# A change to a kernel

A Trainium2 kernel in Tile. Each change is traced through the code before it is run; then its result is given, and at the end why.

## The inputs

From the reference program:

~~~python
D_MODEL = 1024
BATCH = 1
SEQ = 512
DEPTH = 1
D_MIX = D_MODEL
HEAD_DIM = 64
ATTN_HEADS = (D_MIX // 2) // HEAD_DIM
ATTN_DIM = ATTN_HEADS * HEAD_DIM
CONV_DIM = D_MIX - ATTN_DIM
CONV_K = 3
IDX_HEADS = 8
IDX_DIM = 64
IDX_SCALE = (IDX_DIM ** -0.5) * (IDX_HEADS ** -0.5)
TOPK_KEYS_MAX = 256
QUERY_BLOCK = 128
ROPE_THETA = 500000.0
ROPE_DIM = HEAD_DIM // 4
N_EXPERTS = 64
TOP_K_EXPERTS = 8
EXPERT_DIM = 256
SHARED_DIM = 256
ROUTED_SCALE = 2.5
DISPATCH_BLOCK = 128
EPS = 1e-6
IN_SPLITS = (CONV_DIM, CONV_DIM, CONV_DIM, ATTN_DIM, ATTN_DIM, ATTN_DIM,
             IDX_HEADS * IDX_DIM, IDX_DIM, IDX_HEADS)
IN_COLS = sum(IN_SPLITS)
DEPTH_2 = 2
CHUNK = 64
Q_BLOCK = 128
N_MIXERS = 2
N_A = (DEPTH_2 + 1) // 2
N_B = DEPTH_2 // 2
MLA_HEADS = 8
MLA_NOPE = 128
MLA_ROPE = 64
MLA_V = 128
MLA_Q_RANK = 384
MLA_KV_RANK = 256
MLA_IN = MLA_Q_RANK + MLA_KV_RANK + MLA_ROPE
ROPE_THETA_2 = 10000.0
DIFF_HEADS = 8
DIFF_HEAD_DIM = 64
DIFF_V = 2 * DIFF_HEAD_DIM
def setup_inputs(seed=0):
    out = dict(first_inputs(seed))
    for name, value in second_inputs(seed + 1).items():
        if name != "x":
            out[name + "_2"] = value
    return out
def setup_inputs(seed=0):
    import zlib
    import numpy as np
    out = dict(_drawn_inputs(seed))
    spreads = {}
    factors = {'q_norm_g': 8.0,
     'k_norm_g': 8.0,
     'kidx_norm_g': 5.12,
     'mla_g_q_2': 8.0,
     'mla_g_kv_2': 8.0,
     'diff_lam_k1_2': 2.908,
     'diff_lam_q2_2': 56.472,
     'diff_lam_k2_2': 200.0,
     'diff_g_sub_2': 70.75}
    for name, (base, spread) in spreads.items():
        noise = np.random.default_rng([zlib.crc32(name.encode()), seed]).standard_normal(out[name].shape)
        drawn = base * np.exp(spread * noise) if base else spread * noise
        out[name] = __import__('jax').numpy.asarray(drawn.astype(out[name].dtype))
    for name, factor in factors.items():
        out[name] = (out[name] * factor).astype(out[name].dtype)
    return out
~~~

## The kernel

This version passes the check below. Parts that the changes do not touch are left out, as marked.

~~~python
import math
from contextlib import ExitStack, contextmanager
import numpy as np
import concourse.bass as bass
import concourse.tile as tile
from concourse import mybir
from concourse.bass import IndirectOffsetOnAxis
from concourse._compat import with_exitstack
F32 = mybir.dt.float32
F32R = mybir.dt.float32r
BF16 = mybir.dt.bfloat16
I32 = mybir.dt.int32
# ... lines 13 to 19 left out
NT = 4
# ... lines 21 to 60 left out
class _Stream:
    def __init__(self, k, jobs, raw=4, ahead=1):
        self.k, self.jobs = k, jobs
        self.raw, self.ahead = raw, ahead
        self.nd = self.ns = self.ng = 0
# ... lines 66 to 118 left out
    def get(self, joint=False):
        i = self.ng
        self.ng += 1
# ... lines 122 to 156 left out
class _K:
# ... lines 158 to 170 left out
    def slot(self, dt=F32, name="s", shape=None):
        t = self.heap.tile([128, 2048], dt, name=name, tag="h")
        return t
    def ps(self):
        return self.psum.tile([128, 512], F32, name="b", tag="b")
    def sm(self, shape, name, dt=F32, bufs=None):
        return self.small.tile(shape, dt, name=name, bufs=bufs)
# ... lines 178 to 180 left out
    def phase(self):
        with self.tc.tile_pool(name="const", bufs=1) as self.const, self.tc.tile_pool(name="small", bufs=2) as self.small:
# ... lines 183 to 193 left out
        mm(ps, s[0], m[1], start=start, stop=False)
        mm(ps, s[1], m[0], start=False, stop=False)
        mm(ps, s[0], m[0], start=False, stop=stop)
# ... lines 197 to 229 left out
        ps = self.ps()
# ... lines 231 to 242 left out
    def proj(self, hT, nk, tiles, n=512, hook=None, w=None):
        ps = [self.ps() for _ in range(NT)]
# ... lines 245 to 294 left out
        w, ps = self.head.pop(0)
# ... lines 296 to 396 left out
    def heads_T(self, dst, ps, g=None, scale=None):
# ... lines 398 to 675 left out
        ps = self.proj(hT, 8, (0, 4), hook=ada_feed)
# ... lines 677 to 904 left out
    def moe_consts(self):
        nc, V, a, P = self.nc, self.nc.vector, self.a, self.outer
# ... lines 907 to 909 left out
        self.iota_b = P.tile([128, 256], BF16, name="iota_b")
        V.tensor_copy(self.iota_b, io)
        pi = P.tile([128, 1], I32, name="pidi")
        nc.gpsimd.iota(pi, pattern=[[0, 1]], base=0, channel_multiplier=1)
        self.pid = P.tile([128, 1], F32, name="pid")
        V.tensor_copy(self.pid, pi)
        self.before = P.tile([128, 128], BF16, name="before")
        V.tensor_scalar(self.before, self.iota_b[:, :128], self.pid, None, OP.is_gt)
        self.ident_b = P.tile([128, 128], BF16, name="ident_b")
        V.tensor_copy(self.ident_b, self.ident)
        self.ones = P.tile([128, 128], BF16, name="ones")
        V.memset(self.ones, 1.0)
        self.rb = P.tile([128, NE], F32, name="rb")
        self.row(self.rb, a["router_bias"], 0, NE)
        self.tie = P.tile([NE, NE + 1], F32, name="tie")
        tf = tmp[:NE, 384:384 + NE + 1]
        V.tensor_copy(tf[:, :NE], self.iota_b[:NE, :NE])
        V.tensor_copy(tf[:, NE:], self.pid[:NE])
        V.tensor_scalar(self.tie, tf, -1.0, float(FIX), OP.mult, OP.add)
        V.tensor_scalar(self.tie, self.tie, 0.0, float(1 << 17), OP.max, OP.mult)
        V.scalar_tensor_tensor(self.tie, tf, -1.0, self.tie, op0=OP.mult, op1=OP.add)
        V.tensor_scalar(self.tie, self.tie, float(NE - 1), None, OP.add)
        self.evb = P.tile([NE, 2], BF16, name="evb")
        V.tensor_copy(self.evb, self.pid[:NE].to_broadcast([NE, 2]))
        self.slot_row = P.tile([128, 1], F32, name="slot_row")
        V.tensor_scalar(self.slot_row, self.pid, float(S), None, OP.add)
        self.idc = P.tile([128, NT, 3], BF16, name="idc")
        V.tensor_copy(self.idc[:, :, 0], self.pid.to_broadcast([128, NT]))
        for tt in range(NT):
            V.memset(self.idc[:, tt, 1:2], float(tt * 128))
        V.memset(self.idc[:, :, 2:3], 1.0)
        self.acc = self.dram.tile([S + CAP, D], F32, name="acc")
    def moe_pads(self):
        nc, V = self.nc, self.nc.vector
        z = self.t2k()
        V.memset(z, 0.0)
        for i in range(2):
            nc.sync.dma_start(out=self.acc[S:, i * 512:i * 512 + 512], in_=z)
    def moe_cols(self, hT, i, q, ks=range(8)):
        w, n, ps = self.head[i]
        for kc in ks:
            xH, xL = hT(kc)
            self.mm3(ps[:n, q], (w[0][:, kc], w[1][:, kc]), (xH[:, q], xL[:, q]), kc == 0, kc == 7)
    def moe_block(self, hT, h2d, x1d):
        nc, V, a, st = self.nc, self.nc.vector, self.a, self.st
        st.raw, st.ahead = MOE_RAW, 0
        late = slice(256, 512)
        self.moe_cols(hT, 0, late)
        units = self.moe_units()
        blocks = [(ranks, b, rows) for ranks, nb in units for b, rows in enumerate(nb)]
        NB = len(blocks)
        iota_b, pid, before, ident_b, ones = self.iota_b, self.pid, self.before, self.ident_b, self.ones
        rb, tie, evb, slot_row, idc = self.rb, self.tie, self.evb, self.slot_row, self.idc
        ms = self.slot(F32, "ms")
        dummy = self.sm([128, 1], "dummy", bufs=1)
        nc.scalar.activation(dummy, pid, AF.Sigmoid)
        rt = self.t2k()[:NE]
        nc.scalar.activation(rt, self.head[0][2][:NE], AF.Copy)
        st.pump(st.ns)
        st.more()
        acc = self.acc
        Mb = self.const.tile([128, NT, NE], BF16, name="Mb")
        Mp = self.const.tile([128, NT, NE], BF16, name="Mp")
        pos = self.const.tile([128, NT, NE], F32, name="pos")
        pos_b = self.const.tile([128, NT, NE], BF16, name="pos_b")
        g = self.const.tile([128, NT, NE], F32, name="g")
        vals = self.const.tile([128, NT, NE, 3], BF16, name="vals")
        perm_b = self.const.tile([NE, NE], BF16, name="perm_b")
        perm_r = self.const.tile([NE, NE], F32R, name="perm_r")
        self.perm = self.const.tile([1, NE], I32, name="perm")
        ig = self.const.tile([128, NB], I32, name="ig")
        isc = self.const.tile([128, NB], I32, name="isc")
        isc2 = self.const.tile([64, NB], I32, name="isc2")
        gt = self.const.tile([128, NB], F32, name="gt")
        def pack(v, g, tmp):
            rest = g
            for i in range(3):
                V.tensor_copy(v[:, :, :, i], rest)
                if i < 2:
                    r2 = tmp[i]
                    V.tensor_tensor(out=r2, in0=rest, in1=v[:, :, :, i], op=OP.subtract)
                    rest = r2
        def tables(c, ig, is_):
            n = c.shape[1]
            tk = self.sm([128, 8], "tk")[:, :n]
            nv = self.sm([128, 8], "nv")[:, :n]
            V.tensor_tensor(out=tk, in0=c[:, :, 0], in1=c[:, :, 1], op=OP.add)
            V.tensor_scalar(nv, c[:, :, 2], -1.0, 1.0, OP.mult, OP.add)
            V.scalar_tensor_tensor(ig, nv, 4096.0, tk, op0=OP.mult, op1=OP.add)
            V.scalar_tensor_tensor(is_, nv, slot_row, tk, op0=OP.mult, op1=OP.add)
        def gates(c, gt):
            V.tensor_tensor(out=gt, in0=c[:, :, 2], in1=c[:, :, 1], op=OP.add)
            V.tensor_tensor(out=gt, in0=gt, in1=c[:, :, 0], op=OP.add)
        cuts = [0, 2, 4] + list(range(8, NB, 8)) + [NB]
        pend = {}
        masks = {}
# ... lines 1006 to 1012 stand in the diff
                                in0=iota_b[:, None, b * 128:b * 128 + w].to_broadcast([128, NT, w]),
                                in1=pos_b[:, :, r + m:r + m + 1].to_broadcast([128, NT, w]), op=OP.is_equal)
        def cut(i):
            return max(c for c in cuts if c <= i), min(c for c in cuts if c > i)
        def table_step(i):
            lo, hi = cut(i)
            if i == lo:
                pend[0] = self.ps()
            if i not in masks:
                table_mask(i)
# ... lines 1023 to 1029 stand in the diff
                c = self.sm([128, 8, 3], "tc")
# ... lines 1031 to 1037 stand in the diff
            P = masks.pop(i)
            ranks = blocks[i][0]
            r, n = ranks[0], len(ranks)
            o = 32 + (i - lo) * 6
            for tt in range(NT):
                nc.tensor.matmul(ps[:, o:o + 3 * n], P[:, tt], vals[:, tt, r:r + n].rearrange("p n c -> p (n c)"),
                                 start=tt == 0, stop=tt == NT - 1)
        def gate_end(i, ps):
            lo, hi = cut(i)
            n = hi - lo
            c = self.sm([128, 8, 3], "tg")
            src = ps[:, 32:80].rearrange("p (n c) -> p n c", c=6)
            V.tensor_copy(c[:64, :n], src[:64, :n, 0:3])
            x = lo
            while x < hi:
                y = x
                while y < hi and len(blocks[y][0]) == len(blocks[x][0]):
                    y += 1
                s = 3 * (len(blocks[x][0]) - 1)
                V.tensor_copy(c[64:, x - lo:y - lo], src[64:, x - lo:y - lo, s:s + 3])
                x = y
            gates(c[:, :n], gt[:, lo:hi])
        nt = [0]
        def table_upto(n):
            while nt[0] < min(n, NB):
                table_step(nt[0])
                nt[0] += 1
        def gather(x, idx):
            nc.gpsimd.indirect_dma_start(out=x, out_offset=None, in_=h2d,
                                         in_offset=IndirectOffsetOnAxis(ap=idx, axis=0),
                                         bounds_check=S - 1, oob_is_err=False)
        def scatter(o, idx):
            nc.gpsimd.indirect_dma_start(out=acc, out_offset=IndirectOffsetOnAxis(ap=idx, axis=0),
                                         in_=o, in_offset=None, compute_op=OP.add)
        xg = self.tok_tiles("xg")
        ng = [0]
        def gather_upto(n):
            while ng[0] < min(n, NB):
                i = ng[0]
                table_upto(min(c for c in cuts if c > i))
                ranks, _, rows = blocks[i]
                rows += 64 * (len(ranks) - 1)
                gather(xg(i % 4)[:rows], ig[:rows, i:i + 1])
                ng[0] += 1
        te = lambda x: x.rearrange("p (t e) -> p t e", e=NE)
        def route():
            yield 1
            pst = self.ps()
            for tt in range(NT):
                self.tr(pst[:, tt * NE:tt * NE + NE], rt[:, tt * 128:tt * 128 + 128])
            sc, bz, wk, _ = [te(ms[:, i * 256:i * 256 + 256]) for i in range(4)]
            nc.scalar.activation(sc, te(pst[:, :NT * NE]), AF.Sigmoid)
            V.tensor_tensor(out=bz, in0=sc, in1=rb[:, None, :].to_broadcast([128, NT, NE]), op=OP.add)
            m8 = [self.sm([128, 8], "m8", bufs=4) for _ in range(NT)]
            for tt in range(NT):
                V.max(m8[tt], bz[:, tt])
            for tt in range(NT):
                V.match_replace(wk[:, tt], m8[tt], bz[:, tt], -3e38)
            V.tensor_tensor(out=Mb, in0=wk, in1=bz, op=OP.not_equal)
            yield 2
            psc, psm = self.ps(), self.ps()
            for tt in range(NT):
                nc.tensor.matmul(psc[:NE, 0:NE], ones[:, :NE], Mb[:, tt], start=tt == 0, stop=tt == NT - 1)
            for tt in range(NT):
                nc.tensor.matmul(psc[:NE, NE:NE + 2], Mb[:, tt], ones[:, 0:2], start=tt == 0, stop=tt == NT - 1)
            for tt in range(NT):
                nc.tensor.matmul(psm[:NE, tt * 128:tt * 128 + 128], Mb[:, tt], ident_b, start=True, stop=True)
            key = ms[:NE, 1536:1536 + NE + 1]
            V.scalar_tensor_tensor(key, psc[:NE, 0:NE + 1], float(NE), tie, op0=OP.mult, op1=OP.add)
            cm = ms[:NE, 1664:1664 + NE]
            V.tensor_scalar(cm, key[:, :NE], key[:, NE:], None, OP.is_gt)
            rank = self.sm([NE, 1], "rank", bufs=1)
            V.tensor_reduce(rank, cm, AX.X, OP.add)
            V.tensor_scalar(perm_b, iota_b[:NE, :NE], rank, None, OP.is_equal)
            MT = ms[:NE, 1280:1536].bitcast(BF16)
            nc.scalar.activation(MT, psm[:NE], AF.Copy)
            yield 1
            psp = self.ps()
            for tt in range(NT):
                nc.tensor.matmul(psp[:, tt * NE:tt * NE + NE], MT[:, tt * 128:tt * 128 + 128], perm_b,
                                 start=True, stop=True)
            V.tensor_copy(Mp, te(psp[:, :256]))
            psn = self.ps()
            nc.tensor.matmul(psn[:2, 0:NE], evb, perm_b, start=True, stop=True)
            V.tensor_copy(self.perm, psn[0:1, 0:NE])
            st.order = True
            yield 1
            psp = self.ps()
            for tt in range(NT):
                o = psp[:, tt * NE:tt * NE + NE]
                for t2 in range(tt + 1):
                    nc.tensor.matmul(o, before if t2 == tt else ones, Mp[:, t2], start=t2 == 0, stop=t2 == tt)
# ... lines 1130 to 1140 stand in the diff
            s4 = self.sm([128, NT], "gs", bufs=1)
            V.tensor_reduce(s4, gu, AX.X, OP.add)
            r4 = self.sm([128, NT], "gr", bufs=1)
            V.reciprocal(r4, s4)
            for tt in range(NT):
                V.tensor_scalar(gu[:, tt], gu[:, tt], r4[:, tt:tt + 1], 2.5, OP.mult, OP.mult)
            yield 2
            psg = self.ps()
            for tt in range(NT):
                self.tr(psg[:NE, tt * 128:tt * 128 + 128], gu[:, tt])
            gT = self.slot(F32R, "gt")[:NE]
            self.split(gT[:, 0:512], gT[:, 512:1024], psg[:NE])
            yield 1
            psg = self.ps()
            for tt in range(NT):
                for i in range(2):
                    nc.tensor.matmul(psg[:, tt * NE:tt * NE + NE], gT[:, i * 512 + tt * 128:i * 512 + tt * 128 + 128],
# ... lines 1158 to 1170 stand in the diff
                    self.moe_cols(hT, i, late, ks)
                    yield
            _, (_, _, g0), (_, _, g1), (_, _, u0) = self.head
            t = self.slot(F32R, "sht")
            sT = lambda f: (t[:, f * 512:f * 512 + 512], t[:, 1024 + f * 512:1536 + f * 512])
            def act(f, pg, pu):
                sg = self.t2k()
                nc.scalar.activation(sg, pg, AF.Silu)
                V.tensor_tensor(out=sg, in0=sg, in1=pu, op=OP.mult)
                self.split(*sT(f), sg)
            act(0, g0, u0)
            wH, wL = st.get()
            u1 = self.ps()
            for kc in range(8):
                self.mm3(u1, (wH[:, kc], wL[:, kc]), hT(kc), kc == 0, kc == 7)
                if kc % 2:
                    yield
            act(1, g1, u1)
            self.shT = sT
        def shared_down():
            wH, wL = st.get()
            sT = self.shT
            sh = self.slot(F32, "sh")
            for tt in range(NT):
                q = slice(tt * 128, tt * 128 + 128)
                o = sh[:, (tt % 2) * 1024:(tt % 2) * 1024 + 1024]
                for n in range(2):
                    ps = self.ps()
                    c = slice(n * 512, n * 512 + 512)
                    for f in range(2):
                        H, L = sT(f)
                        self.mm3(ps, (H[:, q], L[:, q]), (wH[:, f, c], wL[:, f, c]), f == 0, f == 1)
                    (nc.scalar.copy if n else V.tensor_copy)(o[:, c], ps)
                    if n:
                        nc.scalar.dma_start(out=acc[tt * 128:tt * 128 + 128], in_=o)
                    yield
        for i in range(NT):
            nc.gpsimd.memset(xg(i), 0.0)
        work = shared()
        for j, n in enumerate(route()):
            st.pump(st.ns)
            if j in MORE:
                st.more()
            for _ in range(n):
                next(work, None)
        for _ in work:
            pass
        def xpose(x):
            t = self.slot(F32R, "xet")
            xv = x.rearrange("p (d k) -> p k d", k=8)
            for j in range(2):
                self.trs(t[:, j * 512:j * 512 + 512].rearrange("p (a b) -> p a b", b=128),
                         t[:, 1024 + j * 512:1536 + j * 512].rearrange("p (a b) -> p a b", b=128),
                         [xv[:, 4 * j + i] for i in range(4)])
            r = lambda t: t.rearrange("p (a b) -> p a b", b=128)
            return r(t[:, :1024]), r(t[:, 1024:])
        def up(ps, xT, w, half):
            o = ps.rearrange("p (m n) -> p m n", m=2)
            for kk in range(4):
                kc = 4 * half + kk
                self.mm3(o, (xT[0][:, kc], xT[1][:, kc]), (w[0][:, :, kk], w[1][:, :, kk]), kc == 0, kc == 7)
        def act(sg, ps, rows):
            nc.scalar.activation(sg[rows, :256], ps[rows, :256], AF.Silu)
            V.tensor_tensor(out=sg[rows, 256:], in0=sg[rows, :256], in1=ps[rows, 256:], op=OP.mult)
        def act_t(sg):
            av = sg[:, 256:].rearrange("p (f k) -> p k f", k=2)
            t = self.small.tile([128, 256], F32, name="aet", bufs=4)
            ps = self.ps()
            for f in range(2):
                self.tr(ps[:, f * 128:f * 128 + 128], av[:, f])
            nc.scalar.activation(t, ps[:, :256], AF.Copy)
            return t
        def down(aT, w, gate, o, rows):
            for n in range(2):
                ps = self.ps()
                c = slice(n * 512, n * 512 + 512)
                for f in range(2):
                    nc.tensor.matmul(ps, aT[:, f * 128:f * 128 + 128], w[:, f, c], start=f == 0, stop=f == 1)
                if n:
                    nc.scalar.activation(o[rows, c], ps[rows], AF.Copy, scale=gate[rows])
# ... lines 1251 to 1262 left out
                    xT[b] = xpose(xg(b % 4))
        def acts(u, m, pss):
            ranks, nb = units[u]
            rows = slice(64 * m, 64 * m + 64) if len(ranks) > 1 else slice(0, 128)
            if m == 0:
                sgs[u] = [self.t2k("sg") for _ in nb]
            for sg, ps in zip(sgs[u], pss):
                act(sg, ps, rows)
            if m + 1 == len(ranks):
                ready.append(u)
        def acts_t():
            for u in ready:
                aTs[u] = [act_t(sg) for sg in sgs.pop(u)]
            ready.clear()
        def overflow():
            W = 96
            NB4 = 4
            psq = self.ps()
            for tt in range(NT):
                nc.tensor.matmul(psq[:NE, 0:2], Mp[:, tt], ones[:, 0:2], start=tt == 0, stop=tt == NT - 1)
            nc.tensor.matmul(psq[:NE, 2:4], perm_b, evb, start=True, stop=True)
            cap = self.sm([NE, 1], "cap", bufs=1)
            f2 = self.sm([NE, 1], "cap2", bufs=1)
            V.memset(cap, float(CAPS[0][1]))
            for (e, c0), (_, c1) in zip(CAPS, CAPS[1:]):
                V.tensor_scalar(f2, pid[:NE], float(e), float(c1 - c0), OP.is_ge, OP.mult)
                V.tensor_tensor(out=cap, in0=cap, in1=f2, op=OP.add)
            base = self.sm([NE, NB4], "base", bufs=1)
            for b in range(NB4):
                V.tensor_scalar(base[:, b:b + 1], cap, 128.0 * b, None, OP.add)
            cn = self.sm([NE, 4], "cn", bufs=1)
            V.tensor_copy(cn, psq[:NE, 0:4])
            fl = self.sm([NE, NB4], "fl", bufs=1)
            flb = self.sm([NE, NB4], "flb", BF16, bufs=1)
            V.tensor_tensor(out=fl, in0=cn[:, 0:1].to_broadcast([NE, NB4]), in1=base, op=OP.is_gt)
            V.tensor_copy(flb, fl)
            psf = self.ps()
            nc.tensor.matmul(psf[:NE, 0:NB4], before[:NE, :NE], flb, start=True, stop=True)
            nc.tensor.matmul(psf[:, NB4:2 * NB4], ones[:NE, :], flb, start=True, stop=True)
            tot = self.sm([128, NB4 + 1], "tot", bufs=1)
            V.memset(tot, 0.0)
            for b in range(NB4):
                V.tensor_tensor(out=tot[:, b + 1:b + 2], in0=tot[:, b:b + 1], in1=psf[:, NB4 + b:NB4 + b + 1], op=OP.add)
            pl = self.sm([NE, NB4], "pl", bufs=1)
            V.tensor_tensor(out=pl, in0=tot[:NE, 0:NB4], in1=psf[:NE, 0:NB4], op=OP.add)
            V.scalar_tensor_tensor(pl, fl, -4096.0, pl, op0=OP.mult, op1=OP.add)
            V.tensor_scalar(pl, pl, 4096.0, None, OP.add)
            lst = self.ps()
            tmp = self.slot(F32, "ms")[:NE].bitcast(BF16)
            oh = tmp[:, 0:NB4 * W].rearrange("p (a b) -> p a b", b=W)
            col = tmp[:, 1024:1024 + (NB4 + 2) * 128].rearrange("p (a b) -> p a b", b=128)
            V.tensor_copy(col[:, 0], cn[:, 2:3].to_broadcast([NE, 128]))
            V.tensor_copy(col[:, 1], pid[:NE].to_broadcast([NE, 128]))
            for b in range(NB4):
                V.tensor_scalar(oh[:, b], iota_b[:NE, :W], pl[:, b:b + 1], None, OP.is_equal)
                V.tensor_copy(col[:, 2 + b], base[:, b:b + 1].to_broadcast([NE, 128]))
            for i in range(3):
                for b in range(NB4):
                    nc.tensor.matmul(lst[:, i * W:i * W + W], col[:, i if i < 2 else 2 + b], oh[:, b],
                                     start=b == 0, stop=b == NB4 - 1)
            ll = self.const.tile([128, 3, W + 1], F32, name="ll")
            V.memset(ll, 0.0)
            V.tensor_copy(ll[:, :, 0:W], lst[:, 0:3 * W].rearrange("p (a b) -> p a b", b=W))
            li = self.const.tile([128, 1], I32, name="li")
            nov = self.const.tile([128, 1], I32, name="nov")
            V.tensor_copy(li, ll[:, 0, 0:1])
            V.tensor_copy(nov, tot[:, NB4:])
            self.over = (ll, W), li, nov
        transpose_in(0)
        for i, (op, u, m) in enumerate(ops):
            ranks, nb = units[u]
            if i == 2:
                for _ in shared_down():
                    table_upto(min(nt[0] + 1, 9))
            if i == 40:
                overflow()
            if i > len(ops) - 4:
                st.raw = 3
            if i == len(ops) - 8:
                X = self.tok_tiles("x1")
                for tt in range(NT):
                    nc.scalar.dma_start(out=X(tt), in_=x1d[tt * 128:tt * 128 + 128])
# ... lines 1345 to 1354 stand in the diff
                    up(ps, xT[b], w, 0)
                acts_t()
                w = st.get(True)
                for b, ps in zip(bs, pss):
# ... lines 1359 to 1364 stand in the diff
                if u in ready:
                    acts_t()
                w = st.get()
                rows = slice(64 * m, 64 * m + 64) if len(ranks) > 1 else slice(0, 128)
                if m == 0:
                    outs[u] = []
                    for _ in nb:
                        if not half:
                            t = self.slot(F32, "eo")
                            half.extend([t[:, 1024:], t[:, :1024]])
                        outs[u].append(half.pop())
                for b, n in enumerate(nb):
                    i = first[u] + b
                    down(aTs[u][b], w, gt[:, i:i + 1], outs[u][b], rows)
                    scatter(outs[u][b][rows][:n], (isc2 if m else isc)[:n, i:i + 1])
        over, li, nov = self.over
        ll, W = over
        nreg = nc.values_load(nov[0:1, 0:1], min_val=0, max_val=W)
        with self.tc.For_i(0, nreg) as _:
            ereg = nc.sync.value_load(li[0:1, 0:1], min_val=0, max_val=NE - 1)
            wt = []
            src = {nm: a[nm][0, bass.ds(ereg, 1)].rearrange("e (p k) n -> p (e k) n", k=k)
                   for nm, k in (("w1", 8), ("w3", 8), ("w2", 2))}
            for i in range(2):
                wv = self.slot(F32, f"ov_{i}")
                v = wv.rearrange("p (m k n) -> p m k n", m=2, n=256)
                for m, nm in enumerate(("w1", "w3")):
                    nc.sync.dma_start(out=v[:, m], in_=src[nm][:, 4 * i:4 * i + 4])
                wt.append(wv)
            wv = self.slot(F32, "ov_w2")
            nc.sync.dma_start(out=wv.rearrange("p (k n) -> p k n", k=2), in_=src["w2"])
            wt.append(wv)
            oe = self.sm([128, NE], "ov_oe", bufs=1)
            V.tensor_scalar(oe, iota_b[:, :NE], ll[:, 1, 0:1], None, OP.is_equal)
            oeb = oe[:, None, :].to_broadcast([128, NT, NE])
            px = self.sm([128, NT], "ov_px", bufs=1)
            gx = self.sm([128, NT, 1], "ov_gx", bufs=1)
            tmp = te(self.t2k()[:, :256])
            V.tensor_tensor(out=tmp, in0=pos, in1=oeb, op=OP.mult)
            V.tensor_reduce(px, tmp, AX.X, OP.add)
            V.tensor_scalar(px, px, ll[:, 2, 0:1], None, OP.subtract)
            tmp = te(self.t2k()[:, :256])
            V.tensor_tensor(out=tmp, in0=g, in1=oeb, op=OP.mult)
            V.tensor_reduce(gx[:, :, 0], tmp, AX.X, OP.add)
# ... lines 1409 to 1415 stand in the diff
                for tt in range(NT):
                    nc.tensor.matmul(ps[:, o:o + 3], P[:, tt], v[:, tt], start=tt == 0, stop=tt == NT - 1)
            ig1 = self.sm([128, 1], "ov_ig", I32, bufs=1)
            is1 = self.sm([128, 1], "ov_is", I32, bufs=1)
            gt1 = self.sm([128, 1], "ov_gt", bufs=1)
            c, cg = self.sm([128, 8, 3], "tc")[:, :1], self.sm([128, 8, 3], "tg")[:, :1]
            V.tensor_copy(c[:, 0], ps[:, 0:3])
            V.tensor_copy(cg[:, 0], ps[:, 3:6])
            tables(c, ig1, is1)
            gates(cg, gt1)
            gather(xg(0), ig1)
            xTe = xpose(xg(0))
            H, L = self.slot(F32R, "wh"), self.slot(F32R, "wl")
            four = lambda t: t.rearrange("p (m k n) -> p m k n", m=2, n=256)
            ps = self.ps()
            for i in range(2):
                self.split(H, L, wt[i])
                up(ps, xTe, (four(H), four(L)), i)
            sg = self.t2k("sg")
            act(sg, ps, slice(0, 128))
            aT = act_t(sg)
            o = wt[0][:, :1024]
            down(aT, wt[2].rearrange("p (k n) -> p k n", k=2), gt1, o, slice(0, 128))
            scatter(o, is1)
            l2 = self.t2k()[:, 0:3 * W + 3].rearrange("p (a b) -> p a b", b=W + 1)
            V.tensor_copy(l2, ll)
            V.tensor_copy(ll[:, :, 0:W], l2[:, :, 1:W + 1])
            V.tensor_copy(li, ll[:, 0, 0:1])
        return X, acc
    def moe_sum(self, X, acc, xT, xd):
        E = self.tok_tiles("ar")
        for tt in range(NT):
            self.nc.sync.dma_start(out=E(tt), in_=acc[tt * 128:tt * 128 + 128])
        def prep(tt):
            V = self.nc.vector
            V.tensor_tensor(out=E(tt), in0=E(tt), in1=self.gate2, op=OP.mult)
            V.tensor_tensor(out=X(tt), in0=X(tt), in1=E(tt), op=OP.add)
            self.nc.scalar.dma_start(out=xd[tt * 128:tt * 128 + 128], in_=X(tt))
            self.to_T1(X, xT, tt)
        return prep
    def ln_rows(self, g, b, l):
        t = self.slot(F32, "lnrow")
        self.row(t[:, :D], g, l * D, D)
        self.row(t[:, D:], b, l * D, D)
        return t[:, :D], t[:, D:]
    def ln_half(self, X, lst, tt, n):
        if n == 0:
            lst[tt] = self.sm([128, 2, 6], "ln_st", bufs=4)
        self.nc.vector.bn_stats(lst[tt][:, n], X(tt)[:, n * 512:n * 512 + 512])
    def ln(self, y, st, g, b):
        V = self.nc.vector
        mv = self.sm([128, 2], "ln_mv")
        V.bn_aggr(mv, st)
        r = self.rsqrt(mv[:, 1:2], 1, 1.0, 1e-5, "ln_r")
        V.scalar_tensor_tensor(y, y, mv[:, 0:1], g, op0=OP.subtract, op1=OP.mult)
        V.scalar_tensor_tensor(y, y, r, b, op0=OP.mult, op1=OP.add)
    def ln_done(self, X, rows, add, out):
        hT, save = out
        lst = {}
        def half(tt, ps, n):
            add(tt, ps, n)
            self.ln_half(X, lst, tt, n)
        def f(tt, *pss):
            for i, ps in enumerate(pss):
                half(tt, ps, 2 - len(pss) + i)
            self.ln(X(tt), lst[tt], *rows)
            if save is not None:
                self.nc.scalar.dma_start(out=save[tt * 128:tt * 128 + 128], in_=X(tt))
            yield
            if hT is not None:
                self.to_T1(X, hT, tt)
            yield self
        return half, f
    def reload(self, d):
        Y = self.tok_tiles("y")
        for tt in range(NT):
            self.nc.scalar.dma_start(out=Y(tt), in_=d[tt * 128:tt * 128 + 128])
        return Y
    def out_start(self, mix, X):
        V = self.nc.vector
# ... lines 1496 to 1927 left out
~~~

## The check

Each version is built for the chip and then run in the instruction-level simulator with its race detector on. The run must end, and the outputs must be finite and agree with the reference within bounds. A version can fail by a data race, a semaphore race, a deadlock, NaN or inf, wrong values, a read of memory that it has not written, or a refusal by the build. The simulator fills memory that was never written with NaN and refuses most reads of bytes that still belong to an earlier tile. Tile gives a tile its slot at its first write; tiles of one tag take their slots in the order in which the code first writes them, while other ready work may be reordered; a deadlock over slots is found when the kernel is built. The race detector takes semaphore waits and drains, with what follows from them, as order. Queue order serves between TensorE's matmuls and transposes, except in the row-tile case below; on another engine it does not order a compute instruction's write after an earlier compute instruction's read, whatever the distance. It also counts as data races, when nothing orders them, two engines on one PSUM bank and 32-partition quadrant, reads included; two matmuls from different row tiles of one tiling mode into one bank and quadrant; and two Pool instructions in which different Q7 cores both read or both write the same 16 partitions, the cores being counted from each operand's start partition. A wait on an engine's compute instruction covers its earlier compute instructions. Most reads of SBUF or PSUM bytes last written under another tensor's name are refused, padding included.

## Change 1, to the kernel above

~~~diff
--- before.py
+++ after.py
@@ -1006,7 +1006,7 @@
         def table_mask(i):
             ranks, b, _ = blocks[i]
             r, n = ranks[0], len(ranks)
-            P = masks[i] = self.small.tile([128, NT, 128], BF16, name="P", bufs=2)
+            P = masks[i] = self.small.tile([128, NT, 128], BF16, name="P", bufs=4)
             for m in range(n):
                 w = 128 // n
                 V.tensor_tensor(out=P[:, :, m * w:m * w + w],
@@ -1023,7 +1023,7 @@
             for tt in range(NT):
                 nc.tensor.matmul(pend[0][:, (i - lo) * 3:(i - lo) * 3 + 3], masks[i][:, tt], idc[:, tt],
                                  start=tt == 0, stop=tt == NT - 1)
-            if lo:
+            if lo > 2:
                 gate_step(i, pend[0])
             if i + 1 == hi:
                 n = hi - lo
@@ -1031,7 +1031,7 @@
                 V.tensor_copy(c[:, :n], pend[0][:, :n * 3].rearrange("p (n c) -> p n c", c=3))
                 tables(c[:, :n], ig[:, lo:hi], isc[:, lo:hi])
                 V.tensor_copy(isc2[:, lo:hi], isc[64:, lo:hi])
-                if lo:
+                if lo > 2:
                     gate_end(i, pend[0])
         def gate_step(i, ps):
             lo, _ = cut(i)
@@ -1130,11 +1130,10 @@
             V.scalar_tensor_tensor(pos, Mp, -4096.0, te(psp[:, :256]), op0=OP.mult, op1=OP.add)
             V.tensor_scalar(pos_b, pos, 4096.0, None, OP.add)
             V.tensor_scalar(pos, pos, 4096.0, None, OP.add)
-            table_mask(0)
-            table_mask(1)
+            for i in range(4):
+                table_mask(i)
             yield 2
-            table_upto(2)
-            gather_upto(2)
+            gather_upto(4)
             V.tensor_scalar(perm_r, iota_b[:NE, :NE], rank, None, OP.is_equal)
             gu = te(ms[:, 1024:1280])
             V.tensor_tensor(out=gu, in0=sc, in1=Mb, op=OP.mult)
@@ -1158,13 +1157,12 @@
                                      perm_r, start=i == 0, stop=i == 1)
             V.tensor_copy(g, te(psg[:, :256]))
             pack(vals, g, (sc, bz))
-            yield 1
-            psg = self.ps()
-            for i in range(2):
-                gate_step(i, psg)
-            gate_end(1, psg)
-            yield 1
-            gather_upto(4)
+        def first_gates():
+            for lo in (0, 2):
+                psg = self.ps()
+                for i in (lo, lo + 1):
+                    gate_step(i, psg)
+                gate_end(lo + 1, psg)
         def shared():
             for i in (1, 2, 3):
                 for ks in (range(4), range(4, 8)):
@@ -1345,10 +1343,11 @@
                 self.mla_consts()
             if op == "up":
                 bs = range(first[u], first[u + 1])
-                table_upto(min(nt[0] + 2, ng[0] + 10))
-                for i in range(nt[0], min(nt[0] + 2, ng[0] + 12, NB)):
-                    if i not in masks:
-                        table_mask(i)
+                if i:
+                    table_upto(min(nt[0] + 2, ng[0] + 10))
+                    for i in range(nt[0], min(nt[0] + 2, ng[0] + 12, NB)):
+                        if i not in masks:
+                            table_mask(i)
                 w = st.get(True)
                 pss = [self.ps() for _ in bs]
                 for b, ps in zip(bs, pss):
@@ -1359,6 +1358,8 @@
                     up(ps, xT[b], w, 1)
                 if m + 1 == len(ranks):
                     transpose_in(u + 1)
+                    if u == 0:
+                        first_gates()
                     gather_upto(first[min(u + 2, len(units))] + 3)
                 acts(u, m, pss)
             else:
@@ -1409,7 +1410,7 @@
             vx = self.sm([128, NT, 1, 3], "ov_v", BF16, bufs=1)
             pack(vx, gx, [self.sm([128, NT, 1], "gres", bufs=2) for _ in range(2)])
             ps = self.ps()
-            P = self.small.tile([128, NT, 128], BF16, name="P", bufs=2)
+            P = self.small.tile([128, NT, 128], BF16, name="P", bufs=4)
             for tt in range(NT):
                 V.tensor_scalar(P[:, tt], iota_b[:, :128], px[:, tt:tt + 1], None, OP.is_equal)
             for o, v in ((0, idc), (3, vx[:, :, 0])):
~~~

### Trace

**Step 1. Hunks, in the diff's order.**
- `table_mask`: tag "P" in the small pool goes from `bufs=2` to `bufs=4`.
- `table_step`, twice: `if lo` becomes `if lo > 2`, so cut (2,4) no longer runs `gate_step` and `gate_end` inline.
- `route`, positions: four masks are built instead of two, and `gather_upto(4)` replaces `table_upto(2)` with `gather_upto(2)`.
- `route`, tail: two `yield 1` go, as do the inline gates of blocks 0 and 1 and the late `gather_upto(4)`. A new `first_gates` takes two PSUM "b" tiles and writes `gt[:, 0:4]`.
- Loop: the `table_upto` and mask prefetch now run only when `i` is nonzero.
- Loop: `first_gates()` runs after `transpose_in(u + 1)` when `u == 0`.
- Overflow loop: the "P" tile takes the same `bufs=4`.

**Step 2. Masks in slots.** With `cuts = [0, 2, 4, 8, ...]`, `table_mask(0..3)` fills four "P" slots, each [128, 4, 128] bf16, 1,024 bytes per partition. Tag growth is 2 KiB; the pool total is left out and cannot be formed. Each mask is last read in `gate_step`, so all four stay live until `first_gates`. Does anything write a fifth mask before that? In `route`, `gather_upto(4)` calls `table_upto(2)` and then `table_upto(4)`; `if i not in masks` is false for 0 to 3, so no mask is added. `transpose_in(0)` reaches only `xpose` in its printed lines. In the first trip `if i:` is false at i = 0. That guard closes the gap before the first "up" finishes.

**Step 3. When does `first_gates` run?** It needs `m + 1 == len(ranks)` with u = 0. If unit 0 has one rank, that is ops[0]. If unit 0 were paired, the second "up" would come with i nonzero, and `table_upto` would ask for a fifth mask before the four are read: a slot cycle. `units` and `CAPS` come from left-out lines. The printed evidence: `overflow` builds capacity by expert rank starting from `CAPS[0][1]`, ranks past the first `FIX` are sorted by load, and pairing with `64 * m` rows is the form for small experts. The cuts 0, 2, 4 and the old `gate_end(1, psg)` fit a first expert of multiple blocks. No printed line shows a paired unit 0; this stays a residual doubt.

**Step 4. Tables by hand.** `gather_upto(4)`, i = 0: `table_upto(2)`. Step 0: lo = 0, a new `pend[0]`, columns 0:3. Step 1: columns 3:6, `i + 1 == hi`, copy of 6 columns, `tables` into `ig[:, 0:2]`, `isc[:, 0:2]`, then `isc2`. Gathers 0 and 1 follow. i = 2: `table_upto(4)` takes another bank for lo = 2 and fills `ig[:, 2:4]`; gathers 2 and 3 follow. Each index column is written before its gather reads it. What do these tables need from the gates? They use `idc`, masks and `slot_row` only, all ready from `moe_consts` and the mask code.

**Step 5. Moved gathers 2 and 3.** They write `xg(2)` and `xg(3)`. `nc.gpsimd.memset(xg(i), 0.0)` for all four precedes the driver loop over `route()`, so rows skipped by `bounds_check` hold zero. Memset to DMA on the same tiles is a tracked dependency, for which Tile writes the semaphore. `h2d` is already read by gathers 0 and 1 at this very place.

**Step 6. `vals` before the gates.** `pack(vals, g, (sc, bz))` is now the last statement of `route`, after its last yield. Does it run? `for j, n in enumerate(route())` resumes the generator until it is exhausted, so the tail executes before `for _ in work`. `first_gates` comes later in the op loop, so its matmuls read written `vals`.

**Step 7. Gates by hand.** `first_gates`, lo = 0: `gate_step(0)` writes columns 32:35 (or 32:38 for a pair), `gate_step(1)` writes 38:41. `gate_end(1)`: cut is (0, 2), n = 2, `src[:64, :2, 0:3]` is columns 32:35 and 38:41, all written. For the upper half s = 0 with one rank. lo = 2 repeats this in a second bank, with `gate_end(3)` writing `gt[:, 2:4]`. Groups in one bank: the PSUM page of the Trainium skill says `first_mm` clears bits over the bank, not data; group 0 is finished before group 1 starts, so its sums stay. The DVE copy follows the matmuls by a tracked read-after-write on that tile, so no two engines meet in the bank.

**Step 8. Is `gt` ready?** `down(...gt[:, i:i + 1]...)` for u = 0 follows its "up", as `aTs[u]` needs `acts`. Blocks 0 to 3 are therefore gated before any use. If unit 0 spans more than four blocks, the rest come through inline gates with lo ≥ 4.

**Step 9. Middle trip.** After `first_gates`, `gather_upto(first[2] + 3)`: if two-block units, 7 gathers, so `table_upto(8)`. Step 4 takes a mask in the slot released by `gate_step(0)`, an earlier instruction in code order. lo = 4 > 2, so the mask is popped at once; steps 5 to 7 likewise. `gate_end(7)` fills `gt[:, 4:8]`. Gathers 4 to 6 overwrite `xg(0..2)`, whose transposes for units 0 and 1 stand earlier in the code. Later prefetch keeps at most two masks, under four. `shared_down` at i = 2 finds the early masks gone.

**Step 10. PSUM slots.** At `first_gates`, `pss` is live and released only by `acts`. Each `psg` is filled, copied and freed in turn; neither waits on `acts`. `transpose_in` and the old `pend[0]` already took banks in this stretch, and `i == 0` now holds no open `pend[0]`. The bank count is left out, but no cycle shows.

**Step 11. Shadowed `i`, yields, last trip.** The inner `for i` overwrites the outer index only after its uses at `i == 2`, `i == 40` and `len(ops)`; the "down" branch sets its own `i`. Two fewer yields leave j at 0 to 6; `if j in MORE` may then skip an `st.more()` if MORE holds 7 or 8. `MORE` and `more` are left out, so no failure can be shown. Remaining shared work is drained by `for _ in work`. The overflow loop writes and reads one "P" per trip after all masks are popped; operands there are unchanged.

**Step 12. Weighing.** No printed line yields a failure. The riskiest new access is the fifth "P" write against four long-lived masks; `if i:` together with `first_gates()` before `gather_upto(...)` closes it for a single-rank unit 0. The remaining doubts are a paired unit 0 and the streaming schedule under fewer yields, both unseen. The forecast is that the version passes, with a slot deadlock as the likeliest alternative.

Verdict before the run: it passes the check (chance of passing: 75 in 100).

### Result

The version passed the check. It also gave the right result on a Trainium2 chip.

## Why change 1 passed

A near version deadlocked:

~~~text
DeadlockException: Deadlock detected!
Tile P_3792 (needed by I-3793, InstTensorTensor from kernel.py::1012) is waiting for a slot of tag 'P' (without tag= or offset=, a tile's tag is its name) of pool 'small' (bufs=4); all of that tag's slots are held by P_3556, P_3558, P_3560, P_3562.
If the tiles on a line above must be live at the same time, raise bufs= for their tag or give some of them another tag.
  line 1925, in kernel: with tile.TileContext(nc) as tc:
~~~

From that version to this one:

~~~diff
--- before.py
+++ after.py
@@ -1342,6 +1342,4 @@
                     nc.scalar.dma_start(out=X(tt), in_=x1d[tt * 128:tt * 128 + 128])
                 self.mla_consts()
-            if i == 1:
-                first_gates()
             if op == "up":
                 bs = range(first[u], first[u + 1])
@@ -1361,4 +1359,6 @@
                 if m + 1 == len(ranks):
                     transpose_in(u + 1)
+                    if u == 0:
+                        first_gates()
                     gather_upto(first[min(u + 2, len(units))] + 3)
                 acts(u, m, pss)
~~~

Four masks are built in `route` and stay live until their last reads, the matmuls of `gate_step`, which takes each mask by `masks.pop(i)`. All four `bufs=4` slots of tag "P" are then held, so a fifth `table_mask` needs a slot that only the reads in `first_gates` give back.

The tightest place is the end of unit 0's "up": `gather_upto(first[min(u + 2, len(units))] + 3)` asks for at least five gathers if each unit has a block, so `table_upto` goes past the cut at 4 and builds mask 4. The passing version calls `first_gates()` just before that line; `if i:` keeps the trip's earlier prefetch away.

The near version called it at `if i == 1:`, one trip later. Its trip 0 reached `gather_upto` with masks 0 to 3 not yet read by `gate_step`. The message fits: P_3792, needed by the InstTensorTensor of line 1012, the `V.tensor_tensor` in `table_mask`, waits while P_3556, P_3558, P_3560 and P_3562 hold tag 'P'. It names tiles, not blocks, but nothing frees masks 0 to 3 before the trip at i = 1, so the four held are those masks.

The check's text gives the order: tiles of one tag are first written in code order, while other ready work may be reordered. The late reader cannot be moved ahead here: `gate_step` makes the first write of `psg`, a tile of tag "b", which must follow the first write of the `pend[0]` for the cut at 4, and that matmul reads mask 4. Tile found this while building, so that version reached no chip; the passing one was right on a chip.

The trace in hindsight. Steps 2, 9 and 12 decided it: the four masks are freed only by `gate_step`, and `first_gates()` stands before `gather_upto`. The recounts agree: 1,024 bytes per "P" tile, seven yields left in `route` (j from 0 to 6), gate columns 32:35 and 38:41.

Step 3 guessed that unit 0 is single-rank, from left-out `units` and `CAPS`. The pass settles it: a paired unit 0 would have asked for mask 4 at the next "up", before `first_gates`. Step 11 left `MORE` open and step 10 the PSUM slot count; the pass settles that neither fails.

To carry over. When a change keeps as many tiles of one tag live until a deferred reader as its `bufs` allows, walk in code order to the next first write of that tag, through helpers such as `gather_upto`, and check that the reader comes before it.
